# A change to a kernel

A Trainium2 kernel in raw Bass. Each change is traced through the code before it is run; then its result is given, and at the end why.

## The inputs

From the reference program:

~~~python
D_MODEL = 1024
BATCH = 1
SEQ = 2048
DEPTH = 1
GRID_W = 64
CTX_LEN = 256
N_HEADS = 8
N_KV_HEADS = 2
HEAD_DIM = 64
WINDOW = 128
BLOCK = 128
ROPE_BASE = 10000.0
M_HEADS = 4
M_DIM = 128
CHUNK = 128
CONV_W = 3
ATT_WIDTH = N_HEADS * HEAD_DIM
KV_WIDTH = N_KV_HEADS * HEAD_DIM
M_WIDTH = M_HEADS * M_DIM
MIX_WIDTH = ATT_WIDTH + M_WIDTH
IN_SPLITS = (ATT_WIDTH, KV_WIDTH, KV_WIDTH, M_WIDTH, M_WIDTH, M_WIDTH, M_WIDTH, 4 * M_HEADS)
IN_COLS = sum(IN_SPLITS)
N_EXPERTS = 16
EXPERT_FF = 512
CAPACITY = 2
EPS = 1e-6
NEG = -1e30
f32 = jnp.float32
D_MIX = D_MODEL
ATTN_HEADS = 4
QK_NOPE_DIM = 128
QK_ROPE_DIM = 64
QK_HEAD_DIM = QK_NOPE_DIM + QK_ROPE_DIM
V_HEAD_DIM = 128
ATTN_WIDTH = ATTN_HEADS * V_HEAD_DIM
Q_LORA_RANK = 256
KV_LORA_RANK = 128
ROPE_THETA = 10000.0
Q_BLOCK = 128
LRU_WIDTH = D_MIX - ATTN_WIDTH
LRU_HEADS = 4
LRU_BLOCK = LRU_WIDTH // LRU_HEADS
CONV_WIDTH = 4
LRU_C = 8.0
IN_PROJ_WIDTH = Q_LORA_RANK + KV_LORA_RANK + QK_ROPE_DIM + 2 * LRU_WIDTH
def setup_inputs(seed=0):
    out = dict(first_inputs(seed))
    for name, value in second_inputs(seed + 1).items():
        if name != "x":
            out[name + "_2"] = value
    return out
def setup_inputs(seed=0):
    import zlib
    import numpy as np
    out = dict(_drawn_inputs(seed))
    spreads = {}
    factors = {'norm1_w': 5.118,
     'norm2_w': 6.051,
     'q_norm_w': 8.0,
     'k_norm_w': 8.0,
     'sink': 8.0,
     'mlstm_norm_w': 5.51,
     'norm1_g_2': 3.895,
     'q_a_norm_2': 8.0,
     'kv_a_norm_2': 11.626,
     'q_norm_2': 8.0,
     'k_norm_2': 8.0,
     'lru_ba_2': 64.0,
     'lru_bx_2': 48.728,
     'attn_out_norm_2': 31.2,
     'lru_out_norm_2': 28.024,
     'b_router_group_2': 38.792,
     'b_router_expert_2': 45.272,
     'conv_b_2': 8.0,
     'norm2_g_2': 8.0}
    for name, (base, spread) in spreads.items():
        noise = np.random.default_rng([zlib.crc32(name.encode()), seed]).standard_normal(out[name].shape)
        drawn = base * np.exp(spread * noise) if base else spread * noise
        out[name] = __import__('jax').numpy.asarray(drawn.astype(out[name].dtype))
    for name, factor in factors.items():
        out[name] = (out[name] * factor).astype(out[name].dtype)
    return out
~~~

## The kernel

This version passes the check below. Parts that the changes do not touch are left out, as marked.

~~~python
from contextlib import ExitStack
import concourse.bass as bass
import numpy as np
from concourse import mybir
F32 = mybir.dt.float32
BF16 = mybir.dt.bfloat16
I32 = mybir.dt.int32
U32 = mybir.dt.uint32
ALU = mybir.AluOpType
ACT = mybir.ActivationFunctionType
AX = mybir.AxisListType.X
P = 128
D = 1024
KD = D // P
SEQ = 2048
CTX = 256
ROWS = CTX + SEQ
# ... lines 18 to 20 left out
HEADS, KV_HEADS, HEAD = 8, 2, 64
ATT_W, KV_W = HEADS * HEAD, KV_HEADS * HEAD
M_HEADS, M_DIM = 4, 128
M_W = M_HEADS * M_DIM
FM_COLS = 1024
TM1 = [(0, 512), (512, 256), (1792, 512), (2304, 272), (2576, 256)]
TM1_W = sum(n for _, n in TM1)
# ... lines 28 to 36 left out
class Chain:
    def __init__(self, engine, sem, turn=0, per=0, first=0):
        self.engine, self.sem, self.base, self.n = engine, sem, turn * per + first, 0
    def done(self, ins):
        ins.then_inc(self.sem, 1)
        self.n += 1
        self.engine.wait_ge(self.sem, self.base + self.n)
class Stage:
    def __init__(self, nc, name):
        self.nc, self.name, self.stack, self.sems = nc, name, ExitStack(), []
# ... lines 47 to 53 left out
    def sb(self, name, shape, dt=F32):
        return self.stack.enter_context(self.nc.sbuf_tensor(f"{self.name}_{name}", shape, dt))
    def ps(self, name, shape, dt=F32):
        return self.stack.enter_context(self.nc.psum_tensor(f"{self.name}_{name}", shape, dt))
# ... lines 58 to 62 left out
def constants(nc, K):
    K["ident"] = nc.alloc_sbuf_tensor("ident", [P, P], F32)
    K["ones"] = nc.alloc_sbuf_tensor("ones", [P, P], F32)
    K["tri_le"] = nc.alloc_sbuf_tensor("tri_le", [P, P], F32)
    K["tri_ge"] = nc.alloc_sbuf_tensor("tri_ge", [P, P], F32)
    K["eps"] = nc.alloc_sbuf_tensor("eps", [P, 1], F32)
# ... lines 69 to 83 left out
class Modulation:
# ... lines 85 to 96 left out
        self.s, self.K, self.NV, self.vectors, self.rows_out = s, K, NV, vectors, rows_out
# ... lines 98 to 106 left out
        self.small_in, self.silued = s.sem("mod_small_in"), s.sem("mod_silued")
        self.landed = [s.sem(f"mod_landed{j}") for j in range(self.BUFS)]
        self.made, self.added, self.turned = s.sem("mod_made"), s.sem("mod_added"), s.sem("mod_turned")
# ... lines 110 to 123 left out
    def load(self, sp, n):
        if n >= self.BUFS:
            sp.wait_ge(self.made, n // self.ACROSS - 1)
        j = n % self.BUFS
        sp.dma_start(self.w[:, j, :, :], self.w_view[:, :, n * BANK:(n + 1) * BANK]).then_inc(self.landed[j], 16)
# ... lines 129 to 145 left out
    def add(self, dve, g):
        dve.wait_ge(self.made, g + 1)
        dve.tensor_tensor(self.row[:, g, :], self.banks[g % len(self.banks)], self.b[:, g, :], ALU.add
                          ).then_inc(self.added, 1)
# ... lines 150 to 170 left out
    def put(self, sp):
        sp.wait_ge(self.added, self.TURNS)
        out = self.rows_out.rearrange("(a g j c) -> a j g c", a=1, j=self.ACROSS, c=BANK)
        for j in range(self.ACROSS):
# ... lines 175 to 197 stand in the diff
def first_modulation(nc, K, results, c, vectors, w_mod, b_mod, norm1, first_weights):
    A, Q = Modulation.ACROSS, Modulation.QUAD
    NV = len(vectors)
    cols, scale1 = results[0], results[1]
    with Stage(nc, "mod1") as s:
# ... lines 203 to 207 left out
        psT = s.ps("psT", [P, BANK])
        landed = [s.sem(f"landed{k}") for k in range(0, KD, 2)]
        names = ("cleared", "small_in", "silued", "made", "added", "turned", "copied", "scaled")
        cleared, small_in, silued, made, added, turned, copied, scaled = (s.sem(n) for n in names)
# ... lines 212 to 266 left out
        self.A, self.Q = Modulation.ACROSS, Modulation.QUAD
# ... lines 268 to 282 left out
    def load(self, sp, g, r, passed):
        if r or not isinstance(g, int) or g > 1:
            sp.wait_ge(self.made, g * 2 - 2 + r)
            sp.sem_inc(passed, 1)
        sp.dma_start(self.w[:, :], self.w_mod[bass.ds(g * P - P, P), (1 + r) * self.A * BANK:(2 + r) * self.A * BANK]
                     ).then_inc(self.landed, 16)
    def choose_c(self, pool, g, par):
        if not isinstance(g, int) or g > 2:
            pool.wait_ge(self.made, g * 2 - 4)
        pool.tensor_copy(self.cb[:, par, :], self.c[:, bass.ds(g - 1, 1), :].rearrange("p k v -> p (k v)")).then_inc(self.c_ready, 1)
    def product(self, pe, g, r, par, bank):
        pe.wait_ge(self.c_ready, g)
        pe.wait_ge(self.landed, g * 32 - 16 + 16 * r)
        for j in range(self.A):
            mm = pe.matmul(bank[j * self.Q:(j + 1) * self.Q, :], self.cb[:, par, :], self.w[:, j * BANK:(j + 1) * BANK],
                           start=True, stop=True, tile_position=(0, j * self.Q))
        mm.then_inc(self.made, 1)
    def add(self, dve, g, r, bank):
        if isinstance(g, int) and g == 1:
            dve.wait_ge(self.small_in, self.SMALL)
        else:
            dve.wait_ge(self.added, g * 2 - 3 + r)
        dve.wait_ge(self.made, g * 2 - 1 + r)
        dve.tensor_tensor(self.row[:, r, :], self.row[:, r, :], bank, ALU.add).then_inc(self.added, 1)
# ... lines 307 to 328 left out
def first_projection(nc, K, groups, first_weights, late_mod, rope, q_norm, k_norm, taps, tm_out, qT_out, kT_out, conv_out, tm_k,
                     gate_rows):
    TB, G, D2 = 2, 256, M_DIM
    w, x, x_landed = first_weights.w, first_weights.x, first_weights.x_landed
    n_cols, fm_lo, tm_chunks = w.shape[2], 768, TM1
    H, W, KEEP = HEADS + KV_HEADS, ATT_W + KV_W, ATT_W + 128
    NF, NC = FM_COLS // P, len(tm_chunks)
    NT = TB * NC
    U, NB = NF + NT, 3
    MOD_AFTER = (NF + 4, NF + 8)
    L = G + 2
    total = sum(g[1] for g in groups)
    Q_UNITS = M_W // P
# ... lines 342 to 349 stand in the diff
        sq = s.sb("sq", [P, D])
        st = s.sb("st", [P, TB, 3])
        hT = s.sb("hT", [P, 2, KD, G])
        fm = s.sb("fm", [P, 2, NF, L])
        tm = s.sb("tm", [P, TB, TM1_W])
        wt = s.sb("wt", [P, W])
        cs = s.sb("cs", [P, 2, TB, 64])
        qsq = s.sb("qsq", [P, TB, W])
        qst = s.sb("qst", [P, TB, 3, H])
        t = s.sb("t", [P, 4, W // 2])
        o = s.sb("o", [P, TB, W])
        oT = s.sb("oT", [P, TB, 4, P])
        okT = s.sb("okT", [P, TB, P])
        tap = s.sb("tap", [P, 3, NF])
        y = s.sb("y", [P, NF, G])
        kt = s.sb("kt", [P, TB, 4, P])
        psT = s.ps("psT", [P, 4, BANK])
        psU = s.ps("psU", [P, NB, BANK])
        psX = s.ps("psX", [P, BANK])
        mod = LateModulation(nc, s, *late_mod)
        fixed = s.sem("fixed")
        FIXED = 16 * (H + 1)
        cs_landed = [s.sem(f"cs_landed{j}") for j in range(2)]
        tm_stored = [s.sem(f"tm_stored{j}") for j in range(TB)]
# ... lines 374 to 380 left out
        qv = qT_out.rearrange("(g p) t -> p g t", p=P)
        cv = conv_out.rearrange("(f p) t -> p f t", p=P)
        kv = tm_k.rearrange("(t p) c -> p t c", p=P)
        def late(g, by=1):
            return not isinstance(g, int) or g >= by
        def turns(engine, body):
            at = 0
            for m, (xs, n, A, B) in enumerate(groups):
                after = None
                if m + 1 < len(groups):
                    after = (at + n, (at + n) % 2, 0, *groups[m + 1][:1], *groups[m + 1][2:])
                if n > 1:
                    body(at, at % 2, (at + 1, (at + 1) % 2, 1, xs, A, B))
                    with engine.Fori(0, (n - 2) // 2) as q:
                        for r in range(2):
                            i = q * 2 + (1 + r)
                            body(i + at, (at + 1 + r) % 2, (i + (at + 1), (at + r) % 2, i + 1, xs, A, B))
                body(at + n - 1, (at + n - 1) % 2, after)
                at += n
            assert all(g[1] == 1 or g[1] % 2 == 0 for g in groups)
        first = (0, 0, 0, groups[0][0], *groups[0][2:])
        @block.sync
        def _(sp):
            def load(g, par, i, xs, A, B):
                for j in range(TB):
                    if late(g):
                        sp.wait_ge(turned, g * TB * 2 - TB * 2 + 2 * (j + 1))
                    sp.dma_start(x[:, j, :], xs[bass.ds(i * G + j * P, P), :]).then_inc(x_landed[j], 16)
# ... lines 409 to 425 stand in the diff
            sp.dma_start(tap[:, :, :], taps).then_inc(fixed, 16)
            mod.load_small(sp)
            turns(sp, body)
            mod.put(sp)
        @block.vector
        def _(dve):
# ... lines 432 to 442 left out
            def rotate(b, par):
# ... lines 444 to 450 left out
                for j in range(TB):
# ... lines 452 to 457 left out
                    cos = cs[:, par, j, 0:32].unsqueeze(1).to_broadcast([P, H, 32])
                    sin = cs[:, par, j, 32:64].unsqueeze(1).to_broadcast([P, H, 32])
                    tv = [t[:, q, :].rearrange("p (h d) -> p h d", d=32) for q in range(4)]
# ... lines 461 to 468 left out
                    if late(b) and j == 0:
                        dve.wait_ge(q_turned, b * 3)
                    for half, (x0, x1, op) in enumerate(((tv[0], tv[1], ALU.subtract), (tv[2], tv[3], ALU.add))):
                        c = slice(32 * half, 32 * half + 32)
                        dve.tensor_tensor(oq[:, :, :, c],
                                          x0[:, 0:HEADS, :].rearrange("p (kv g) d -> p kv g d", kv=KV_HEADS),
                                          x1[:, 0:HEADS, :].rearrange("p (kv g) d -> p kv g d", kv=KV_HEADS), op
# ... lines 476 to 493 stand in the diff
                for q in (1, 2):
                    ins = dve.scalar_tensor_tensor(out=y[:, f, :], in0=fm[:, par, f, q:q + G], scalar=tap[:, q, f:f + 1],
                                                   in1=y[:, f, :], op0=ALU.mult, op1=ALU.add)
                    if q == 1:
                        ch.done(ins)
                ins.then_inc(conved, 1)
            def body(g, par, following):
                if following:
                    norm(*following)
# ... lines 503 to 509 stand in the diff
                    for c, lo, n, at, by in chunks_of(g):
# ... lines 511 to 523 stand in the diff
            dve.tensor_scalar(wt[:, 0:ATT_W], wt[:, 0:ATT_W], -HEAD ** -0.5, None, ALU.mult).then_inc(w_ready, 1)
            dve.wait_ge(w_ready, 1)
# ... lines 526 to 535 stand in the diff
        def _(act):
            def root(g, par, i, xs, A, B):
                for j in range(TB):
                    act.wait_ge(dch, g * 2 * TB + j + 1)
                    act.activation(st[:, j, 1:2], st[:, j, 0:1], ACT.Sqrt, bias=K["eps"][:, 0:1]).then_inc(rooted, 1)
# ... lines 541 to 549 left out
            def q_root(b):
                for j in range(TB):
                    act.wait_ge(summed, b * TB + (j + 1))
                    act.activation(qst[:, j, 1, :], qst[:, j, 0, :], ACT.Sqrt, scale=1.0 / HEAD, bias=K["eps"][:, 0:1]
                                   ).then_inc(q_rooted, 1)
            def q_keep(b):
                if late(b):
                    act.wait_ge(q_stored, b * 48)
                for j in range(TB):
                    act.wait_ge(q_turned, b * 3 + (j + 1))
# ... lines 560 to 570 stand in the diff
                act.wait_ge(k_turned, b * TB + (j + 1))
                act.activation(kt[:, j, :, :], psX[:, :].rearrange("p (h d) -> p h d", h=4), ACT.Copy).then_inc(k_kept, 1)
            def body(g, par, following):
                if following and late(g):
# ... lines 575 to 591 stand in the diff
                    q_keep(g - 1)
                    gate_conv(g - 1)
            root(*first)
# ... lines 595 to 614 stand in the diff
                        if late(g):
                            pe.wait_ge(hT_ready, g * TB * 2 - TB * 2 + 2 * j + h + 1)
                        for k in range(4 * h, 4 * h + 4):
# ... lines 618 to 620 left out
            def turn_q(b, part):
                pe.wait_ge(rotated, b * (4 * TB) + (4 * TB if part == 2 else 4 * (part + 1)))
# ... lines 623 to 633 left out
            def turn_k(b, j, q_done):
                pe.wait_ge(silued, b + 1)
                if j:
                    pe.wait_ge(k_kept, b * TB + j)
                else:
                    pe.wait_ge(q_kept, q_done * 3)
                    if not isinstance(b, int) or b > 0:
                        pe.wait_ge(k_kept, b * TB)
                for h in range(4):
                    mm = pe.transpose(psX[:, h * P:(h + 1) * P], y[:, 4 + h, j * P:(j + 1) * P], K["ident"][:, :])
# ... lines 644 to 650 stand in the diff
                    for c, lo, n, at, by in chunks_of(g):
                        columns[NF + j * NC + c] = (j, lo, n)
# ... lines 653 to 666 stand in the diff
                    if same_bank:
                        if same_bank[-1] < NF:
                            pe.wait_ge(fm_kept, g * NF + same_bank[-1] + 1)
                        else:
                            pe.wait_ge(tm_kept, g * NT + same_bank[-1] - NF + 1)
                    elif late(g):
                        pe.wait_ge(tm_kept, g * NT)
                    for k in range(KD):
                        if u < NF:
                            mm = pe.matmul(psU[:, u % NB, 0:G], w[:, k, fm_lo + u * P:fm_lo + (u + 1) * P],
                                           hT[:, par, k, :], start=(k == 0), stop=(k == KD - 1))
                        else:
                            j, lo, n = columns[u]
# ... lines 680 to 707 stand in the diff
            pool.memset(fm[:, :, :, :], 0.0).then_inc(zeroed, 1)
# ... lines 709 to 733 stand in the diff
                if late(g):
                    put_q(g - 1)
                put_tm(g, 1)
                if late(g):
                    put_y(g - 1)
# ... lines 739 to 752 stand in the diff
        self.k_rows, self.v_rows = tm_k, tm1[:, 768:768 + M_W]
        self.kk = stack.enter_context(nc.sbuf_tensor("ml_kk", [P, self.n, M_HEADS, M_DIM], F32))
        self.v = stack.enter_context(nc.sbuf_tensor("ml_v", [P, self.n, M_HEADS, M_DIM + 1], F32))
        self.landed = nc.alloc_semaphore("ml_kv_landed")
        self.ALL = self.n * 32
    def load(self, sp, c):
        for tile, rows in ((self.kk, self.k_rows), (self.v, self.v_rows)):
            sp.dma_start(tile[:, bass.ds(c, 1), :, 0:M_DIM].rearrange("p c h d -> p (c h) d"),
                         rows[bass.ds(c * P, P), :].rearrange("p (h d) -> p h d", h=M_HEADS)).then_inc(self.landed, 16)
def window_attention(nc, K, tm1, qT, kT, sink, att_out, chunk_rows):
# ... lines 763 to 766 left out
    G = HEADS // KV_HEADS
    LO = BANK - SPAN
# ... lines 769 to 771 left out
        ident = s.sb("ident", [P, P], BF16)
# ... lines 773 to 791 left out
        landed = [s.sem(f"landed{j}") for j in range(2)]
# ... lines 793 to 799 left out
        qv = qT.rearrange("(g p) t -> p g t", p=P)
        vv = tm1.rearrange("(t p) c -> p t c", p=P)
        ov = att_out.rearrange("(g p) t -> p g t", p=P)
        def late(n, by):
            return not isinstance(n, int) or n >= by
# ... lines 805 to 843 left out
            pool.tensor_copy(ident[:, :], K["ident"][:, :]).then_inc(fill, 1)
# ... lines 845 to 911 left out
            def body(n, j):
                for g in range(G):
                    pe.wait_ge(exped, n * 2 * G + 2 * g + 2)
                    following(n, j, g, scores)
                    turn(n, j, g)
                    if late(n, 1):
                        for c in ((0,), (1,), (2,), (3, 4))[g]:
                            mix(n - 1, 1 - j, c)
# ... lines 920 to 1013 left out
    NC, H = ROWS // P, M_HEADS
    W = NC * H
# ... lines 1016 to 1121 left out
                dve.tensor_scalar(dg[:, d, :], K["ident"][0:W, 0:W], pm[:, d, P - 1:P], None, ALU.mult).then_inc(scanned, 1)
# ... lines 1123 to 1149 left out
    NC = ROWS // P
    SKIP = CTX // P
    H = M_HEADS
# ... lines 1153 to 1159 left out
        ident = s.sb("ident", [P, P], BF16)
# ... lines 1161 to 1166 left out
        wk = s.sb("wk", [P, 2, H, P])
# ... lines 1168 to 1380 left out
    NT = SEQ // P
# ... lines 1382 to 1385 left out
        wr = s.sb("wr", [P, KD, n_logits])
# ... lines 1387 to 1401 left out
        psX = s.ps("psX", [P, BANK])
        psL = s.ps("psL", [P, BANK])
        nw_landed, w_landed = s.sem("nw_landed"), s.sem("w_landed")
        passed = s.sem("passed")
        mix_landed = [s.sem(f"mix_landed{j}") for j in range(2)]
        direct_landed = [s.sem(f"direct_landed{j}") for j in range(2)]
        x_landed = [s.sem(f"x_landed{j}") for j in range(2)]
# ... lines 1409 to 1505 left out
            def body(n, j):
                if there(n):
                    rest(n, j)
                if there(n + 2):
                    norm(n + 2, j)
# ... lines 1511 to 1581 left out
            def body(n, j):
                if there(n + 1):
                    product(n + 1, 1 - j)
                if there(n + 2):
                    turn(n + 2, j)
                if there(n - 1):
                    route(n - 1)
                if there(n):
                    turn_xn(n, j)
# ... lines 1591 to 1593 left out
            def body(n, j):
                if there(n):
                    r = bass.ds(n * P, P)
                    pool.wait_ge(xn_ready, n + 1)
                    pool.dma_start(x_out[r, :], xo[:, j, :]).then_inc(x_stored[j], 16)
                    pool.dma_start(xn_out[r, :], xn[:, j, :]).then_inc(x_stored[j], 16)
                if there(n - 1):
                    pool.wait_ge(lg_ready, n)
                    pool.dma_start(logits_out[bass.ds(n * P - P, P), :], lg[:, 1 - j, :]).then_inc(l_stored[1 - j], 16)
# ... lines 1603 to 1624 left out
        data = s.sb("data", [P, T, 5, E], BF16)
# ... lines 1626 to 1642 left out
        mod = Modulation(nc, s, mod_results, K, *mod_arrays, [psI[:, 0, 0, :], psM[:, :]],
                         [psI[:, 0, 1, :], psI[:, 1, 0, :], psI[:, 1, 1, :]])
# ... lines 1645 to 1809 left out
        at = s.sb("at", [P, 2, J], I32)
# ... lines 1811 to 1814 left out
        psT = s.ps("psT", [P, 2, BANK])
# ... lines 1816 to 1999 left out
    TB, G, TURNS = 2, 256, SEQ // 256
    H, LB, TAPS = A_HEADS, L_W // P, 4
    n_cols = w_in.shape[1]
    NF = FM_COLS // P
    NP = NF // 2
    U = NP + TB
    L = G + TAPS - 1
    T, F = SEQ // P, ROPE // 2
# ... lines 2008 to 2024 left out
        fm = s.sb("fm", [P, 2, NF, L])
        tm = s.sb("tm", [P, TB, TM2_W])
# ... lines 2027 to 2035 left out
        cs = s.sb("cs", [P, TB, ROPE])
# ... lines 2037 to 2052 left out
        oT = s.sb("oT", [P, TB, 12, P])
# ... lines 2054 to 2058 left out
        sp_ = s.sb("sp", [P, 6, LB])
        wg = s.sb("wg", [P, 2, LB, P])
        xc, r, ig, a, gel, lo = (s.sb(n, [P, LB, G]) for n in ("xc", "r", "ig", "a", "gel", "lo"))
        carried = s.sb("carried", [P, 2, LB])
        nrm = s.sb("nrm", [P, G])
        psT = s.ps("psT", [P, 2, BANK])
        psU = s.ps("psU", [P, 2, BANK])
        psX = s.ps("psX", [P, XB, BANK])
# ... lines 2067 to 2076 left out
        x_landed = [s.sem(f"x_landed{j}") for j in range(TB)]
# ... lines 2078 to 2084 left out
        def late(g, by=1):
            return not isinstance(g, int) or g >= by
# ... lines 2087 to 2093 left out
        last = TURNS - 1
        @block.sync
        def _(sp):
            def load(g):
                for j in range(TB):
                    if late(g):
                        sp.wait_ge(turned, g * (2 * TB) - 2 * TB + 2 * (j + 1))
                    sp.dma_start(x[:, j, :], x_in[bass.ds(g * G + j * P, P), :]).then_inc(x_landed[j], 16)
# ... lines 2102 to 2106 left out
            def body(g, par, follows):
                load_pos(g, par)
                if follows:
                    load(g + 1)
# ... lines 2111 to 2195 left out
            def edges(g, par):
                dve.wait_ge(fm_kept, g * NP + NP)
                if late(g):
                    dve.wait_ge(convolved, g * LB)
                dve.tensor_copy(fm[:, 1 - par, 0:LB, 0:TAPS - 1], fm[:, par, 0:LB, G:L]).then_inc(edged, 1)
# ... lines 2201 to 2613 left out
            def body(g, par, follows):
                if late(g, 2):
                    put_lru(g - 2)
                if late(g):
                    for j in range(TB):
                        put_v(g - 1, j)
                    for j in range(TB):
                        put_turned(g - 1, j)
# ... lines 2622 to 2633 left out
    NT = SEQ // P
    H = A_HEADS
    tile_of = [NT - 1 - n // 2 if n % 2 == 0 else n // 2 for n in range(NT)]
    groups = [-(-(t + 1) // 4) for t in tile_of]
# ... lines 2638 to 2659 left out
        landed = [s.sem(f"landed{j}") for j in range(2)]
# ... lines 2661 to 2673 left out
        before = [sum(groups[n % 2:n:2]) for n in range(NT)]
# ... lines 2675 to 2823 left out
    T, E, G = SEQ // P, EXPERTS2, GROUPS2
# ... lines 2825 to 2827 left out
        bias = s.sb("bias", [P, G + E])
# ... lines 2829 to 2847 left out
        place = s.sb("place", [P, 2, 2, T], I32)
# ... lines 2849 to 2860 left out
        (landed, dch, made, exp_in, exped, marked, counted, spread, tabled) = (s.sem(n) for n in names)
# ... lines 2862 to 2988 left out
    def __init__(self, nc, stack, w_up, w_down):
        self.w_up, self.w_down = w_up, w_down
        self.wu = stack.enter_context(nc.sbuf_tensor("moe2_wu", [P, SLOTS2, KD, 2 * FF2], F32))
        self.wd = stack.enter_context(nc.sbuf_tensor("moe2_wd", [P, SLOTS2, FF2 // P, D], F32))
        self.first = [nc.alloc_semaphore(f"moe2_first{j}") for j in range(SLOTS2)]
    def load(self, sp, e, j, landed):
        sp.dma_start(self.wu[:, j, :, :].rearrange("p k n -> p (k n)"), self.w_up[bass.ds(e, 1), :, :].rearrange("e p n -> p (e n)")
                     ).then_inc(landed, 16)
        sp.dma_start(self.wd[:, j, :, :].rearrange("p k n -> p (k n)"), self.w_down[bass.ds(e, 1), :, :].rearrange("e p n -> p (e n)")
                     ).then_inc(landed, 16)
# ... lines 2999 to 3010 left out
        at = s.sb("at", [P, XB, 1], I32)
# ... lines 3012 to 3015 left out
        psT = s.ps("psT", [P, 2, BANK])
        psD = s.ps("psD", [P, 2, BANK])
        psH = s.ps("psH", [P, BANK])
        landed = [s.sem(f"landed{j}") for j in range(WB)]
# ... lines 3020 to 3026 left out
        def late(u, by):
            return not isinstance(u, int) or u >= by
# ... lines 3029 to 3071 left out
            def body(u, j):
                if late(u, 1) and (not isinstance(u, int) or u + XB - 1 < NU):
                    gather(u + (XB - 1), (j - 1) % XB)
                if late(u, 1):
                    put(u - 1, (j - 1) % 2)
# ... lines 3077 to 3205 left out
def hybrid_blocks(nc, A, out):
    K = {}
    def scratch(name, shape, dt=F32):
        return nc.dram_tensor(name, list(shape), dt).ap()
    def columns(tile, lo, v):
        return [tile[:, lo + k, v:v + 1] for k in range(KD)]
    constants(nc, K)
    mod1, mod2 = scratch("mod1_out", [6 * D]), scratch("mod2_out", [6 * D])
    cols1, s11, s12 = mod1_results = Modulation.results(nc, "mod1", 2)
    gate_rows = nc.alloc_sbuf_tensor("gate_rows", [P, ROWS // P, 16], F32)
    def mod_row(m, n):
        return m.rearrange("(a n) -> a n", a=1)[:, n * D:(n + 1) * D]
    tm1 = scratch("tm1", [ROWS, TM1_W])
    qT, kT = scratch("qT", [4 * P, ROWS]), scratch("kT", [P, ROWS])
# ... lines 3220 to 3229 stand in the diff
    h_dirs = [scratch("h_f", [ROWS, M_W]), scratch("h_b", [ROWS, M_W])]
    gate_cols = nc.alloc_sbuf_tensor("gate_cols", [P, 5, 2, ROWS // P, M_HEADS], F32)
    neg_rows = scratch("neg_rows", [2, ROWS // P * M_HEADS, P])
# ... lines 3233 to 3286 left out
def kernel(**inputs):
# ... lines 3288 to 3317 left out
    feeds, A = {}, {}
    for n, a in arrays.items():
        a = np.ascontiguousarray(a)
        feeds[f"in_{n}"] = a
        A[n] = nc.dram_tensor(f"in_{n}", list(a.shape), mybir.dt.from_np(a.dtype), kind="ExternalInput").ap()
# ... lines 3323 to 3326 left out
~~~

## The check

Each version is built for the chip and then run in the instruction-level simulator with its race detector on. The run must end, and the outputs must be finite and agree with the reference within bounds. A version can fail by a data race, a semaphore race, a deadlock, NaN or inf, wrong values, a read of memory that it has not written, or a refusal by the build. The simulator fills memory that was never written with NaN and refuses most reads of bytes that still belong to an earlier tile. The race detector takes semaphore waits and drains, with what follows from them, as order. Queue order serves between TensorE's matmuls and transposes, except in the row-tile case below; on another engine it does not order a compute instruction's write after an earlier compute instruction's read, whatever the distance. It also counts as data races, when nothing orders them, two engines on one PSUM bank and 32-partition quadrant, reads included; two matmuls from different row tiles of one tiling mode into one bank and quadrant; and two Pool instructions in which different Q7 cores both read or both write the same 16 partitions, the cores being counted from each operand's start partition. A wait on an engine's compute instruction covers its earlier compute instructions. Most reads of SBUF or PSUM bytes last written under another tensor's name are refused, padding included.

## Change 1, to the kernel above

~~~diff
--- before.py
+++ after.py
@@ -175,23 +175,19 @@
             sp.dma_start(out[:, j, :, :], self.row[j * self.QUAD:j * self.QUAD + 1, :, :]).then_inc(self.stored, 16)
         sp.wait_ge(self.stored, 16 * self.ACROSS)
 class FirstWeights:
-    def __init__(self, nc, stack, w_in, ctx):
+    def __init__(self, nc, stack, w_in, x_rows):
         self.w = stack.enter_context(nc.sbuf_tensor("inp1_w", [P, KD, w_in.shape[1]], F32))
         self.x = stack.enter_context(nc.sbuf_tensor("inp1_x", [P, 2, D], F32))
-        self.view, self.ctx = w_in.rearrange("(k p) n -> p k n", p=P), ctx
+        self.view, self.x_rows = w_in.rearrange("(k p) n -> p k n", p=P), x_rows
         self.x_landed = [nc.alloc_semaphore(f"inp1_x_landed{j}") for j in range(2)]
-        self.key_landed, self.ctx_landed, self.rest_landed = (nc.alloc_semaphore(f"inp1_{n}_landed") for n in ("wk", "wc", "wr"))
+        self.fm_landed, self.tm_landed = nc.alloc_semaphore("inp1_fm_landed"), nc.alloc_semaphore("inp1_tm_landed")
     def load(self, sp):
         for j in range(2):
-            sp.dma_start(self.x[:, j, :], self.ctx[j * P:(j + 1) * P, :]).then_inc(self.x_landed[j], 16)
-        q_lo, k_lo, v_lo, o_lo = 768, 768 + M_W, 768 + FM_COLS, 768 + FM_COLS + M_W
-        assert ATT_W == M_W
-        for landed, lo, hi in ((self.key_landed, k_lo, v_lo), (self.ctx_landed, ATT_W, q_lo), (self.ctx_landed, v_lo, o_lo),
-                               (self.ctx_landed, o_lo, self.w.shape[2])):
-            self.load_columns(sp, landed, lo, hi)
+            sp.dma_start(self.x[:, j, :], self.x_rows[j * P:(j + 1) * P, :]).then_inc(self.x_landed[j], 16)
+        self.load_columns(sp, self.fm_landed, 768, 768 + FM_COLS)
+        self.load_columns(sp, self.tm_landed, 0, 768)
     def load_rest(self, sp):
-        for lo in (768, 0):
-            self.load_columns(sp, self.rest_landed, lo, lo + M_W)
+        self.load_columns(sp, self.tm_landed, 768 + FM_COLS, self.w.shape[2])
     def load_columns(self, sp, landed, lo, hi):
         for k in range(0, KD, 4):
             sp.dma_start(self.w[:, k:k + 4, lo:hi], self.view[:, k:k + 4, lo:hi]).then_inc(landed, 16)
@@ -342,8 +338,14 @@
     CTX_CHUNKS = {1: tm_chunks[1], 2: tm_chunks[2], 4: (n_cols - 16, 16)}
     tm_at = [sum(n for _, n in tm_chunks[:c]) for c in range(NC)]
     tm_at_ctx = {1: tm_at[1], 2: tm_at[2], 4: TM1_W - 16}
+    def is_ctx(g):
+        return isinstance(g, int) and g == total - 1
+    def place(g):
+        return 0 if is_ctx(g) else g * G + CTX
+    def tile_of(g):
+        return 0 if is_ctx(g) else g * TB + CTX // P
     def chunks_of(g):
-        if isinstance(g, int) and g == 0:
+        if is_ctx(g):
             return [(c, *CTX_CHUNKS[c], tm_at_ctx[c], by) for c, by in ((1, 2), (2, 1), (4, 2))]
         return [(c, *tm_chunks[c], tm_at[c], 1) for c in range(NC)]
     with Stage(nc, "inp1") as s:
@@ -409,17 +411,17 @@
             def load_rope(g, par):
                 if late(g, 2):
                     sp.wait_ge(rotated, g * (4 * TB) - 4 * TB)
-                sp.dma_start(cs[:, par, :, :], rope[bass.ds(g * G, G), :].rearrange("(j p) d -> p j d", p=P)
+                sp.dma_start(cs[:, par, :, :], rope[bass.ds(place(g), G), :].rearrange("(j p) d -> p j d", p=P)
                              ).then_inc(cs_landed[par], 16)
             def body(g, par, following):
                 load_rope(g, par)
                 if following:
                     load(*following)
-                if late(g):
+                if not late(g):
+                    first_weights.load_rest(sp)
+                if not is_ctx(g):
                     for r in range(2):
-                        mod.load(sp, g, r, passed)
-                else:
-                    first_weights.load_rest(sp)
+                        mod.load(sp, g + 1, r, passed)
             for h in range(H):
                 sp.dma_start(wt[:, h * HEAD:(h + 1) * HEAD],
                              (q_norm if h < HEADS else k_norm).to_broadcast([P, HEAD])).then_inc(fixed, 16)
@@ -476,18 +478,49 @@
                                           ).then_inc(rotated, 1)
                         dve.tensor_tensor(ov[:, HEADS:H, c], x0[:, HEADS:H, :], x1[:, HEADS:H, :], op
                                           ).then_inc(rotated, 1)
+            def rotate_keys(b, par):
+                c = slice(ATT_W, W)
+                dve.wait_ge(tm_kept, b * NT + NT)
+                for j in range(TB):
+                    dve.tensor_tensor(qsq[:, j, c], tm[:, j, c], tm[:, j, c], ALU.mult).then_inc(squared, 1)
+                dve.wait_ge(squared, b * TB + TB)
+                for j in range(TB):
+                    dve.tensor_reduce(qst[:, j, 0, HEADS:H], qsq[:, j, c].rearrange("p (h d) -> p h d", d=HEAD), AX, ALU.add
+                                      ).then_inc(summed, 1)
+                dve.wait_ge(cs_landed[par], b * 8 + (16 - 8 * par))
+                dve.wait_ge(q_turned, b * 3)
+                ch = Chain(dve, qch, b, 4 * TB)
+                dve.wait_ge(q_rooted, b * TB + TB)
+                ch.done(dve.reciprocal(qst[:, :, 2, HEADS:H], qst[:, :, 1, HEADS:H]))
+                kv = tm[:, :, c].rearrange("p j (h d) -> p j h d", d=HEAD)
+                ch.done(dve.tensor_tensor(kv, kv, qst[:, :, 2, HEADS:H].unsqueeze(3).to_broadcast([P, TB, KV_HEADS, HEAD]), ALU.mult))
+                ch.done(dve.tensor_tensor(tm[:, :, c], tm[:, :, c], wt[:, c].unsqueeze(1).to_broadcast([P, TB, KV_W]), ALU.mult))
+                F = HEAD // 2
+                lo, hi = kv[:, :, :, 0:F], kv[:, :, :, F:HEAD]
+                cos, sin = (cs[:, par, :, q * F:(q + 1) * F].unsqueeze(2).to_broadcast([P, TB, KV_HEADS, F]) for q in range(2))
+                tv = [t[:, q, 0:TB * KV_HEADS * F].rearrange("p (j h d) -> p j h d", j=TB, h=KV_HEADS) for q in range(4)]
+                dve.tensor_tensor(tv[0], lo, cos, ALU.mult)
+                dve.tensor_tensor(tv[1], hi, sin, ALU.mult)
+                dve.tensor_tensor(tv[2], hi, cos, ALU.mult)
+                ch.done(dve.tensor_tensor(tv[3], lo, sin, ALU.mult))
+                ov = o[:, :, c].rearrange("p j (h d) -> p j h d", d=HEAD)
+                dve.tensor_tensor(ov[:, :, :, 0:F], tv[0], tv[1], ALU.subtract).then_inc(rotated, 1)
+                dve.tensor_tensor(ov[:, :, :, F:HEAD], tv[2], tv[3], ALU.add).then_inc(rotated, 1)
             def edges(b, par, ends):
-                if ends:
-                    if late(b, 2):
-                        dve.memset(fm[:, par, :, L - 1:L], 0.0).then_inc(edged, 1)
-                        dve.wait_ge(edged, b * 2 - 1)
+                if is_ctx(b):
+                    dve.memset(fm[:, par, Q_UNITS:NF, L - 1:L], 0.0).then_inc(edged, 1)
+                    dve.wait_ge(edged, b * 2 + 1)
+                elif ends:
+                    dve.memset(fm[:, par, :, L - 1:L], 0.0).then_inc(edged, 1)
+                    dve.memset(fm[:, 1 - par, Q_UNITS:NF, 0:1], 0.0).then_inc(edged, 1)
+                    dve.wait_ge(edged, b * 2 + 2)
                 else:
                     dve.tensor_copy(fm[:, par, :, L - 1:L], fm[:, 1 - par, :, 1:2]).then_inc(edged, 1)
                     dve.tensor_copy(fm[:, 1 - par, :, 0:1], fm[:, par, :, L - 2:L - 1]).then_inc(edged, 1)
-                    dve.wait_ge(edged, b * 2)
+                    dve.wait_ge(edged, b * 2 + 2)
             def convolve(b, par, f):
-                ch = Chain(dve, cch, b, 2 * NF, 2 * f)
-                if f == 0 and late(b):
+                ch = Chain(dve, cch, b, 2 * NF, 2 * f - (2 * Q_UNITS if is_ctx(b) else 0))
+                if f == (Q_UNITS if is_ctx(b) else 0) and late(b):
                     dve.wait_ge(y_stored, b * 16)
                     dve.wait_ge(k_turned, b * TB)
                 ch.done(dve.tensor_scalar(y[:, f, :], fm[:, par, f, 0:G], tap[:, 0, f:f + 1], None, ALU.mult))
@@ -503,7 +536,7 @@
                 if late(g):
                     rotate(g - 1, 1 - par)
                     dve.wait_ge(fm_kept, g * NF + NF)
-                    edges(g - 1, 1 - par, isinstance(g, int) and g == 1)
+                    edges(g - 1, 1 - par, is_ctx(g))
                 for j in range(TB):
                     if late(g):
                         dve.wait_ge(tm_stored[j], g * 16)
@@ -511,13 +544,17 @@
                         u = NF + j * NC + c
                         dve.wait_ge(unit, g * U + u + 1)
                         dve.tensor_copy(tm[:, j, at:at + n], psU[:, u % NB, 0:n]).then_inc(tm_kept, by)
-                        if late(g) and j * NC + c < NF:
+                        if is_ctx(g):
+                            at_f = NF * (j * NC + c - by + 1) // NT
+                            for f in range(at_f, NF * (j * NC + c + 1) // NT):
+                                convolve(g - 1, 1 - par, f)
+                        elif late(g) and j * NC + c < NF:
                             convolve(g - 1, 1 - par, j * NC + c)
-                        if late(g) and u in MOD_AFTER:
-                            mod.add(dve, g, MOD_AFTER.index(u), psT[:, MOD_AFTER.index(u), :])
+                        if not is_ctx(g) and u in MOD_AFTER:
+                            mod.add(dve, g + 1, MOD_AFTER.index(u), psT[:, MOD_AFTER.index(u), :])
                     dve.wait_ge(tm_kept, g * NT + (j + 1) * NC)
-                    dve.tensor_copy(gate_rows[:, bass.ds(g * TB + j, 1), 0:8], tm[:, j, TM1_W - 16:TM1_W - 8].unsqueeze(1)).then_inc(gated, 1)
-                    backward = 1 - j if not late(g) else g * (-TB) + (ROWS // P + 1 - j)
+                    dve.tensor_copy(gate_rows[:, bass.ds(tile_of(g) + j, 1), 0:8], tm[:, j, TM1_W - 16:TM1_W - 8].unsqueeze(1)).then_inc(gated, 1)
+                    backward = CTX // P - 1 - j if is_ctx(g) else g * (-TB) + (ROWS // P - 1 - j)
                     dve.tensor_copy(gate_rows[:, bass.ds(backward, 1), 8:16], tm[:, j, TM1_W - 8:TM1_W].unsqueeze(1)).then_inc(gated, 1)
             norm(*first)
             dve.wait_ge(fixed, FIXED)
@@ -526,10 +563,10 @@
             dve.wait_ge(zeroed, 2)
             turns(dve, body)
             last = total - 1
+            rotate_keys(last, last % 2)
             edges(last, last % 2, True)
-            for f in range(NF):
+            for f in range(Q_UNITS, NF):
                 convolve(last, last % 2, f)
-            rotate(last, last % 2)
             mod.finish(dve)
             dve.wait_ge(gated, 2 * TB * total)
         @block.scalar
@@ -560,11 +597,23 @@
                     act.activation(oT[:, j, :, :], psX[:, :].rearrange("p (g t) -> p g t", g=4), ACT.Copy).then_inc(q_kept, 1)
                 act.wait_ge(q_turned, b * 3 + 3)
                 act.activation(okT[:, :, :], psX[:, 0:TB * P].rearrange("p (j t) -> p j t", j=TB), ACT.Copy).then_inc(q_kept, 1)
+            def gate_ctx(b):
+                act.wait_ge(conved, b * NF + NF - Q_UNITS)
+                act.activation(y[:, Q_UNITS:NF, :], y[:, Q_UNITS:NF, :], ACT.Silu).then_inc(silued, 1)
+            def q_root_ctx(b):
+                act.wait_ge(summed, b * TB + TB)
+                act.activation(qst[:, :, 1, HEADS:H], qst[:, :, 0, HEADS:H], ACT.Sqrt, scale=1.0 / HEAD, bias=K["eps"][:, 0:1]
+                               ).then_inc(q_rooted, TB)
+            def k_keep_ctx(b):
+                act.wait_ge(q_turned, b * 3 + 1)
+                act.activation(okT[:, :, :], psX[:, 0:TB * P].rearrange("p (j t) -> p j t", j=TB), ACT.Copy).then_inc(q_kept, 1)
             def gate_conv(b):
                 act.wait_ge(conved, b * NF + NF)
                 act.activation(y[:, :, :], y[:, :, :], ACT.Silu).then_inc(silued, 1)
                 act.wait_ge(silued, b + 1)
                 act.activation(y[:, 0:4, :], y[:, 0:4, :], ACT.Copy, scale=D2 ** -0.5).then_inc(scaled, 1)
+            def K_AT(g):
+                return (Q_UNITS + 2, Q_UNITS + 3) if is_ctx(g) else (3, 5)
             def k_keep(b, j):
                 if late(b) and j == 0:
                     act.wait_ge(k_stored, b * 16)
@@ -575,17 +624,17 @@
                     root(*following)
                 if late(g, 2):
                     act.wait_ge(conved, g * NF - NF)
-                made_from = 0 if late(g) else Q_UNITS
+                made_from = Q_UNITS if is_ctx(g) else 0
                 for u in range(made_from, NF):
                     act.wait_ge(unit, g * U + u + 1)
                     act.activation(fm[:, par, u, 1:1 + G], psU[:, u % NB, 0:G], ACT.Copy
                                    ).then_inc(fm_kept, 1 if u > made_from else 1 + made_from)
-                    if u == NF - 2 and not late(g):
+                    if u == 1 and not late(g):
                         root(*following)
-                    if u == 1 and late(g):
+                    if u == made_from + 1 and late(g):
                         q_root(g - 1)
-                    if u in (3, 5) and late(g, 2):
-                        k_keep(g - 2, u // 2 - 1)
+                    if u in K_AT(g) and late(g, 2):
+                        k_keep(g - 2, K_AT(g).index(u))
                 if following:
                     evacuate(*following)
                 if late(g):
@@ -595,20 +644,21 @@
             evacuate(*first)
             act.wait_ge(zeroed, 2)
             turns(act, body)
+            last = total - 1
+            q_root_ctx(last)
             mod.keep(act, [psT[:, 2 + r, :] for r in range(2)])
-            last = total - 1
             for j in range(TB):
                 k_keep(last - 1, j)
-            gate_conv(last)
+            act.wait_ge(q_stored, 48 * last)
+            k_keep_ctx(last)
+            gate_ctx(last)
             for j in range(TB):
                 k_keep(last, j)
-            q_root(last)
-            q_keep(last)
         @block.tensor
         def _(pe):
             def turn(g, par, i, xs, A, B):
-                if late(g, 3):
-                    pe.wait_ge(mod.added, g * 2 - 4)
+                if late(g, 2):
+                    pe.wait_ge(mod.added, g * 2 - 2)
                 for j in range(TB):
                     pe.wait_ge(x_scaled, g * TB + j + 1)
                     for h in range(2):
@@ -644,7 +694,9 @@
                 mm.then_inc(k_turned, 1)
             def body(g, par, following):
                 pe.wait_ge(hT_ready, g * TB * 2 + TB * 2)
-                made_from = 0 if late(g) else Q_UNITS
+                made_from = Q_UNITS if is_ctx(g) else 0
+                K_AT = (Q_UNITS + 1, Q_UNITS + 2) if is_ctx(g) else (2, 4)
+                Q_AT = (NF + 1, NF + 2, NF + 4) if is_ctx(g) else (NF + 1, NF + 3, NF + 5)
                 stands_for = {made_from: 1 + made_from}
                 columns = {}
                 for j in range(TB):
@@ -653,14 +705,12 @@
                         stands_for[NF + j * NC + c] = by
                 made = [u for u in range(made_from, U) if u < NF or u in columns]
                 if not late(g):
-                    pe.wait_ge(first_weights.key_landed, 16 * 2)
-                elif isinstance(g, int) and g == 1:
-                    pe.wait_ge(first_weights.rest_landed, 16 * 4)
+                    pe.wait_ge(first_weights.fm_landed, 16 * 2)
                 for u in range(made_from, U):
                     if u == NF and following:
                         turn(*following)
                     if u == NF and not late(g):
-                        pe.wait_ge(first_weights.ctx_landed, 16 * 6)
+                        pe.wait_ge(first_weights.tm_landed, 16 * 4)
                     if u not in made:
                         continue
                     same_bank = [v for v in made if v < u and v % NB == u % NB]
@@ -680,28 +730,28 @@
                             mm = pe.matmul(psU[:, u % NB, 0:n], hT[:, par, k, j * P:(j + 1) * P], w[:, k, lo:lo + n],
                                            start=(k == 0), stop=(k == KD - 1))
                     mm.then_inc(unit, stands_for.get(u, 1))
-                    if u + 1 in MOD_AFTER and late(g):
+                    if u + 1 in MOD_AFTER and not is_ctx(g):
                         r = MOD_AFTER.index(u + 1)
-                        if following:
-                            pe.wait_ge(hT_ready, g * TB * 2 + TB * 4)
-                        mod.product(pe, g, r, par, psT[:, r, :])
-                    if u in (2, 4) and late(g, 2):
-                        turn_k(g - 2, u // 2 - 1, g - 1)
-                    if u in (NF + 1, NF + 3, NF + 5) and late(g):
-                        turn_q(g - 1, (u - NF) // 2)
+                        pe.wait_ge(hT_ready, g * TB * 2 + TB * 4)
+                        mod.product(pe, g + 1, r, par, psT[:, r, :])
+                    if u in K_AT and late(g, 2):
+                        turn_k(g - 2, K_AT.index(u), g - 1)
+                    if u in Q_AT and late(g):
+                        turn_q(g - 1, Q_AT.index(u))
             turn(*first)
             turns(pe, body)
             mod.turn(pe, K, [psT[:, 2 + r, :] for r in range(2)])
             last = total - 1
             for j in range(TB):
                 turn_k(last - 1, j, last)
+            pe.wait_ge(rotated, last * (4 * TB) + 2)
+            pe.wait_ge(k_kept, TB * last)
+            for j in range(TB):
+                mm = pe.transpose(psX[:, j * P:(j + 1) * P], o[:, j, ATT_W:W], K["ident"][:, :])
+            mm.then_inc(q_turned, 1)
+            pe.wait_ge(q_kept, last * 3 + 1)
             for j in range(TB):
                 turn_k(last, j, last)
-            for part in range(3):
-                turn_q_last = part
-                if part == 0:
-                    pe.wait_ge(k_kept, TB * total)
-                turn_q(last, turn_q_last)
         @block.gpsimd
         def _(pool):
             pool.memset(tm[:, :, :], 0.0).then_inc(zeroed, 1)
@@ -709,25 +759,26 @@
             def put_k(b):
                 pool.wait_ge(k_kept, b * TB + TB)
                 pool.sem_inc(passed, 1)
-                pool.dma_start(kv[:, bass.ds(b * TB, TB), :], kt[:, :, :, :].rearrange("p j h d -> p j (h d)")).then_inc(k_stored, 16)
+                pool.dma_start(kv[:, bass.ds(tile_of(b), TB), :], kt[:, :, :, :].rearrange("p j h d -> p j (h d)")).then_inc(k_stored, 16)
             def put_q(b):
                 for j in range(TB):
                     pool.wait_ge(q_kept, b * 3 + (j + 1))
                     pool.sem_inc(passed, 1)
-                    pool.dma_start(qv[:, :, bass.ds(b * G + j * P, P)], oT[:, j, :, :]).then_inc(q_stored, 16)
+                    pool.dma_start(qv[:, :, bass.ds(place(b) + j * P, P)], oT[:, j, :, :]).then_inc(q_stored, 16)
                 pool.wait_ge(q_kept, b * 3 + 3)
                 pool.sem_inc(passed, 1)
-                pool.dma_start(kT_out[:, bass.ds(b * G, G)], okT[:, :, :].rearrange("p j t -> p (j t)")).then_inc(q_stored, 16)
+                pool.dma_start(kT_out[:, bass.ds(place(b), G)], okT[:, :, :].rearrange("p j t -> p (j t)")).then_inc(q_stored, 16)
             def put_y(b):
                 pool.wait_ge(scaled, b + 1)
                 pool.sem_inc(passed, 1)
-                pool.dma_start(cv[:, :, bass.ds(b * G, G)], y[:, :, :]).then_inc(y_stored, 16)
+                pool.dma_start(cv[:, :, bass.ds(place(b), G)], y[:, :, :]).then_inc(y_stored, 16)
             def put_tm(g, j):
                 pool.wait_ge(tm_kept, g * NT + (j + 1) * NC)
-                pool.dma_start(tm_out[bass.ds(g * G + j * P, P), W:TM1_W], tm[:, j, W:TM1_W]).then_inc(tm_stored[j], 16)
+                hi = tm_at[3] if is_ctx(g) else TM1_W
+                pool.dma_start(tm_out[bass.ds(place(g) + j * P, P), W:hi], tm[:, j, W:hi]).then_inc(tm_stored[j], 16)
             def body(g, par, following):
-                if late(g):
-                    mod.choose_c(pool, g, par)
+                if not is_ctx(g):
+                    mod.choose_c(pool, g + 1, par)
                 if late(g, 2):
                     put_k(g - 2)
                 put_tm(g, 0)
@@ -739,14 +790,14 @@
             turns(pool, body)
             last = total - 1
             put_k(last - 1)
-            put_y(last)
+            pool.wait_ge(q_kept, last * 3 + 1)
+            pool.dma_start(kT_out[:, 0:CTX], okT[:, :, :].rearrange("p j t -> p (j t)")).then_inc(q_stored, 16)
             put_k(last)
-            put_q(last)
             for j in range(TB):
                 pool.wait_ge(tm_stored[j], 16 * total)
-            pool.wait_ge(q_stored, 48 * total)
+            pool.wait_ge(q_stored, 48 * last + 16)
             pool.wait_ge(k_stored, 16 * total)
-            pool.wait_ge(y_stored, 16 * total)
+            pool.wait_ge(y_stored, 16 * last)
 class ChunkRows:
     def __init__(self, nc, stack, tm_k, tm1):
         self.n = ROWS // P
@@ -3220,10 +3271,10 @@
     conv, tm_k = scratch("conv", [FM_COLS, ROWS]), scratch("tm_k", [ROWS, M_W])
     with ExitStack() as stack:
         mod1_c = stack.enter_context(nc.sbuf_tensor("mod1_c", [P, KD, Modulation.QUAD], F32))
-        first_weights = FirstWeights(nc, stack, A["w_in"], A["ctx"])
+        first_weights = FirstWeights(nc, stack, A["w_in"], A["x"])
         first_modulation(nc, K, mod1_results, mod1_c, [A["c"], A["c_ctx"]], A["w_mod"], A["b_mod"], A["norm1_w"], first_weights)
-        first_projection(nc, K, [(A["ctx"], 1, columns(s11, 0, 1), columns(cols1, 0, 1)),
-                                 (A["x"], SEQ // 256, columns(s11, 0, 0), columns(cols1, 0, 0))],
+        first_projection(nc, K, [(A["x"], SEQ // 256, columns(s11, 0, 0), columns(cols1, 0, 0)),
+                                 (A["ctx"], 1, columns(s11, 0, 1), columns(cols1, 0, 1))],
                          first_weights, (mod1_results, mod1_c, A["w_mod"], A["b_mod"], A["norm2_w"], mod1),
                          A["rope1"], A["q_norm_w"], A["k_norm_w"], A["conv_qk"], tm1, qT, kT, conv, tm_k, gate_rows)
     attT = scratch("attT", [ATT_W, SEQ])
~~~

### Trace

1. The hunks in order.
- `FirstWeights`: x rows replace ctx; semaphores become `fm_landed` and `tm_landed`.
- `is_ctx`, `place`, `tile_of`: ctx becomes group `total-1` = 8; x groups are 0..7.
- SP: rope is read at `place(g)`; `mod.load` takes `g+1` for g = 0..7.
- DVE: new `rotate_keys` (qsq, qst, tm, t, o; `squared`, `summed`, `qch`, `rotated`); changed `edges`, `convolve` (`cch`), convolve spacing, `mod.add`, gate rows, tail.
- ACT: `gate_ctx`, `q_root_ctx`, `k_keep_ctx`, `K_AT`, tail (psX, okT, y).
- PE: `turn` wait on `mod.added`, `K_AT`, `Q_AT`, weight waits, `mod.product`, tail transposes into psX.
- Pool: offsets, `put_tm` width, tail counts.
- Caller: group order.
- Constants: NF=8, NC=5, NT=10, U=18, NB=3, Q_UNITS=4, MOD_AFTER=(12,16).

2. `turns`: body(0) static, g=1..6 in `Fori`, body(7) static with following (8,0,0,ctx), body(8) with none. Inside the loop `following` reaches at most 7, and `b` reaches 8 only in tails, so `is_ctx` always sees an int 8 where needed.

3. Weights. `fm_landed`: two DMAs, 32, waited `16 * 2`. `tm_landed`: two plus two in `load_rest`, 64, waited `16 * 4` at u=8. SP issues `load_rest` after `load(1)`, which waits `turned >= 2, 4`; `turn(*first)` supplies those. Columns 0..768, 768..1792 and 1792..end cover `w`. No cycle.

4. Late modulation, with m = g+1 = 1..8. `load`, `product`, `add` and `choose_c` keep their counts in m. PE `turn(g')` runs in body g'-1 and must follow add(m=g'-1, r=1), count 2(g'-1) = `g*2-2`; g'=2 gives 2, g'=8 gives 14. Product in g waits `hT_ready >= g*4+8`, the evacuation of g+1, which exists for every g≤7. For g=0 `root(1)` moves to u==1, ahead of PE's `turn(1)` at u=8. Consistent.

5. Bank conflict at g=0: does `mod.product` into psT bank 0 meet `evacuate`? The `hT_ready >= 8` wait covers all four evacuations of group 1. In g=8 no product runs, so dropping `if following` is safe.

6. Ctx units. Made: 4..7, then 9, 10, 12, 14, 15, 17, with `by` 2,1,2,2,1,2; `unit` after each is base+10, 11, 13, 15, 16, 18, matching `u+1`. Bank waits: u=4,5,6 have no earlier same-bank unit and wait `tm_kept >= 80`. u=9 waits `fm_kept` for 6; u=12 waits `tm_kept >= 82`; u=14 (bank 2) waits for unit 5; u=15 waits 85; u=17 waits 87. `tm_kept` steps 82, 83, 85, 87, 88, 90, so every wait is on an exact value.

7. Convolve spacing for b=7 in g=8, `at_f = 8*(jNC+c-by+1)//10` to `8*(jNC+c+1)//10`: [0,1), [1,2), [2,4), [4,5), [5,6), [6,8). All eight, in order. f=0 waits `y_stored >= 112` and `k_turned >= 14`; `turn_k(6)` runs at PE u=5,6 and `put_y(6)` in Pool body 7. No cycle.

8. `edges`. b=0..6 add 2 each, waited `b*2+2`; b=7 takes `ends`, reaching 16; b=8 adds 1, waited 17. Slot 0 column 0 for b=0 comes from the Pool memset. The b=7 memset of `fm[:,0,4:8,0:1]` overwrites a column read by convolve(6) in body 7. Is that write after read ordered? `rotate(7)` waits `q_turned >= 21`, reached at PE u=13 of g=7, too early for f=4..7. The `fm_kept >= 72` wait follows ACT's `conved >= g*NF-NF` = 56 at g=8, covering all of convolve(6). That line closes it.

9. `cch` for b=8: base 128 + 2f − 8, f=4 gives 128, the count after b=7. f=4 waits `y_stored >= 128` (`put_y(7)` in Pool body 8) and `k_turned >= 16` (tail `turn_k(7)`). `gate_ctx` waits `conved >= 64+4`. Exact.

10. `rotate_keys(8,0)`, counts. `tm_kept >= 90`; ctx chunk 1 writes tm 512..768, covering c = 512..640. `squared >= 18`, `summed >= 18` and `q_rooted` +2 = 18 presume TB per group in `rotate`; `q_root` confirms `summed` and `q_rooted`, the `squared` lines are left out. `cs_landed[0] >= 80`: groups 0,2,4,6,8 give five loads. `Chain(dve, qch, b, 4*TB)` presumes 8 per `rotate`; those lines are left out. `rotated` reaches 64+2, matching PE's `last*8+2`.

11. `rotate_keys`, memory. It writes tm 512..640 in place; `put_tm(8)` reads from W=640 on, disjoint, and the gate copies read the last 16 columns. `t` and `qsq` were last read in `rotate(7)`; `q_turned >= 24` follows `turn_q(7,2)`, which waits `rotated >= 64`, and also frees `o`. The `qsq` write comes before that wait, but `rotate(7)` already waited on `q_rooted`, behind `summed`. ACT's write of `qst[:,:,1]` follows ACT's `q_keep(7)` waits on `q_turned` 24, which covers the reciprocal reads. tv[0..2] complete under `ch.done(tv[3])`, the check counting a wait as covering earlier instructions. Operands have at most four dims, all SBUF from partition 0.

12. psX in g=8. `turn_k(6,0,7)` at u=5 waits `q_kept >= 21`, `k_kept >= 12`; `k_keep(6,0)` at ACT u=6; `turn_k(6,1)` at PE u=6 waits 13; `k_keep(6,1)` at ACT u=7. PE u=7 needs `fm_kept` for 4 only, and ACT u=6 needs unit 6, issued before `turn_k(6,1)`. No cycle. `turn_q(7,0)` at u=9 writes psX, read by `k_keep(6,1)`. u=9 waits `fm_kept >= 64+7`, the u=6 copy, which precedes both `k_keep(6,0)` and `k_keep(6,1)`. In x groups u=9 (bank 0) also waits for unit 6, but there `k_keep` sat at u=3,5, before it.

13. Is anything else between `k_keep(6,1)` and `turn_q(7,0)`? The first printed line waits `rotated >= 60`; `rotate(7)` runs at the start of DVE body 8, before its `fm_kept >= 72` wait, so it carries nothing from ACT's u=7. PE has `k_kept >= 13` only, from `turn_k(6,1)`. There is no `turn(*following)` in g=8. The remaining lines of `turn_q`, 623 to 633, are left out. The removed tail line `if part == 0: pe.wait_ge(k_kept, TB * total)` supplied that wait outside `turn_q`, which suggests that `turn_q` had no wait covering the latest `k_keep` of the old tail. A wait of the form `k_kept >= b*TB` would give 14 at b=7 and close this, while giving 16 < 18 in the old tail, so both readings fit the printed lines.

14. Correction to step 12: does ACT order `k_keep(6,1)` late enough to collide? It runs after the u=7 copy, waiting `k_turned >= 14`, and reads all of psX. PE meanwhile does u=7, u=9, then the transposes. By the printed lines no wait separates that read from the PE write. The Trainium skill, PSUM — Partial Sum Buffer, states that a TensorE write and a ScalarE read on one bank and quadrant collide.

15. Tail. `turn_k(7,0,8)` waits `q_kept >= 24`; key transposes wait `k_kept >= 16`; `k_keep_ctx` follows `q_stored >= 384` and `q_turned >= 25`; `turn_k(8)` follows `q_kept >= 25`. Pool totals 400, 144, 128 match. `q_root_ctx` precedes `mod.keep`, and `mod.turn` needs only adds already done.

16. DRAM: ctx rows of `qT`, `conv` and `tm1` columns past `tm_at[3]` = 1280 are now unwritten; their readers are left out.

17. Weighing. Counts agree throughout. The one open access is `turn_q(7,0)` writing psX against `k_keep(6,1)` reading it, unordered in the printed lines, and it comes before any later-stage read of unwritten rows. A hidden `k_kept` wait would close it. The forecast is a data race on psX.

Verdict before the run: it fails with a data race (chance of passing: 36 in 100).

### Result

The version read memory that it had not written, or went out of bounds.

~~~text
RuntimeError: Attempt to read data for sbuf tensor inp1_kt (id: 37) accessed memory that's uninitialized
~~~

## Trying a fix

The message names only the tile `inp1_kt`, a read of bytes never written. `kt` is written by `k_keep` and read by the DMA in `put_k`. With x first, `at` is 0 in `turns`, so the `Fori` starts at group 1. There `g` is an expression, and `late(g, 2)` is true for any non-int. Group 1 therefore runs `put_k(g - 2)` with b = -1: its wait is `k_kept` >= -2 + 2 = 0, which passes with nothing kept. `turn_k` and `k_keep` get the same extra turn. The old order entered the loop at group 2. The moved ctx group set it off. Groups 1 and 2 must be static; peeling a pair in `turns` mends all engines and preserves parity. Separately, steps 13 and 14 leave `psX` open; a `k_kept` wait closes it.

~~~diff
--- before.py
+++ after.py
@@ -394,7 +394,10 @@
                 if n > 1:
                     body(at, at % 2, (at + 1, (at + 1) % 2, 1, xs, A, B))
-                    with engine.Fori(0, (n - 2) // 2) as q:
+                    peeled = 2 if at == 0 else 0
+                    for i in range(1, 1 + peeled):
+                        body(i + at, (i + at) % 2, (i + at + 1, (i + at + 1) % 2, i + 1, xs, A, B))
+                    with engine.Fori(0, (n - 2 - peeled) // 2) as q:
                         for r in range(2):
-                            i = q * 2 + (1 + r)
+                            i = q * 2 + (1 + peeled + r)
                             body(i + at, (at + 1 + r) % 2, (i + (at + 1), (at + r) % 2, i + 1, xs, A, B))
                 body(at + n - 1, (at + n - 1) % 2, after)
@@ -738,4 +741,6 @@
                         turn_k(g - 2, K_AT.index(u), g - 1)
                     if u in Q_AT and late(g):
+                        if is_ctx(g) and u == Q_AT[0]:
+                            pe.wait_ge(k_kept, g * TB - TB)
                         turn_q(g - 1, Q_AT.index(u))
             turn(*first)
~~~

Groups 1 and 2 become Python ints, so `late(1, 2)` is false and no engine handles group -1; the loop covers 3 to 6 with parity unchanged. The added wait asks for 14, reached by `k_keep(6, 1)`, which needs only unit 7 and `k_turned` 14, both issued earlier, so no deadlock appears. The open risks are counts in the left-out halves of `rotate`, `norm` and `evacuate`, and later readers of ctx rows now unwritten. A pass is more likely than not. Chance of passing: 71 in 100.

The patched version passed the check.

The pass confirms the cause: groups 0 to 2 are static, and no engine handles group -1. The patch cures the fault (not run on a chip) and gives up some loop compactness. "Groups 1 and 2 must be static" is too strong: 2 is peeled for parity. "needs only unit 7" omits `k_stored` 96. The psX wait guessed at left-out lines, untested alone. The assert still admits a first group of two, which `turns` with this peel cannot run.

## Why change 1 failed

`late` is `not isinstance(g, int) or g >= by`, so a non-int loop variable counts as late whatever `by` is; the rule is the code's own, and the refusal of unwritten reads is the check's. Before the change, static bodies 0 and 1 protected every lag-2 call.

By the code a chip would be harmed too (not run): if its waits on negative values pass, `k_keep(-1, j)` leaves `k_kept` two ahead, so a later `put_k(b)` can store `kt` before group b's keys are in it.

The trace in hindsight. Step 2 stood on the fault: "body(0) static, g=1..6 in `Fori`". It tested only `is_ctx` against that range. No step ran g = 1 through `put_k(g - 2)`, `turn_k(g - 2, ...)` and `k_keep(g - 2, ...)`.

Step 15's total of 144 and step 17's "Counts agree throughout" are false for the failing version: ten `put_k` calls would bring `k_stored` to 160, and `k_turned` and `k_kept` to 20, not 18 (not run). The waits on these two in steps 7, 9 and 12 to 15 have the values the trace gives, but they match the calls it names only after the repair. Step 17's "The one open access" is false as well: the read of `kt` by `put_k(-1)` has no wait on any writer.

The psX pair of steps 12 to 14 gets a `k_kept` wait in the patched version, so its pass does not show whether the pair was open before. The failing run stopped on another fault, and whether a left-out line of `turn_q` already orders the pair cannot be told from the printed lines.

To carry over. When a change reorders groups or shifts the start of a hardware loop, recompute the first loop index and test it against every guard that treats a loop variable as late, such as `late(g, 2)`. Where a guarded call works on an earlier group, the first loop index must be at least the lag of that call, unless the call is kept off negative groups in another way; a guard over a wait alone, such as the one in `load_rope`, does no harm where the wait asks for 0.
